# Hybrid mixer of gated convolutions and attention with a routed expert layer

A Trainium2 kernel in raw Bass, and a series of changes to it. Each change is traced through the code, then its result is given.

The kernel streams weights in halves of 2048 columns: ACT copies each half to a rounded `hi`, the DVE subtracts to get `lo`, and the PE multiplies with both and adds one to `half_used`. A dense loop over `DENSE` halves makes the mixer result `x2` and is followed by routing. Each expert `step` then gathers tokens for the 64 slots of each expert of the next pair through banks 6 and 7 into `xeT`, forms the gate product in `G0` (bank 4) and the up product in `G1` (bank 5), folds both, and, after the first step, runs the `down` products of the pair before. `step(0, 0)` and `step(0, 1)` are straight-line code, and later turns run in a `Fori` loop whose bound is read from `loops`. Counting semaphores order the engines throughout: `half_used` and `lo_made` guard the weight buffers, while `slotted`, `put_made`, `xeT_made` and their like guard the PSUM banks.

## The inputs

The reference program's inputs, by name, type and shape:

~~~text
x: float32 [1, 256, 1024]
mem: float32 [1, 256, 1024]
mix_norm_g: float32 [1, 1024]
mem_norm_g: float32 [1, 1024]
w_in: float32 [1, 1024, 9216]
b_gate: float32 [1, 3072]
conv_a_w: float32 [1, 3, 1024]
w_out_a: float32 [1, 1024, 1024]
b_glu: float32 [1, 2048]
conv_b_w: float32 [1, 31, 1024]
conv_b_b: float32 [1, 1024]
ln_b_g: float32 [1, 1024]
ln_b_b: float32 [1, 1024]
w_out_b: float32 [1, 1024, 1024]
b_out_b: float32 [1, 1024]
w_kv: float32 [1, 1024, 2048]
w_out_x: float32 [1, 1024, 1024]
w_o: float32 [1, 1024, 1024]
ffn_norm_g: float32 [1, 1024]
w_group: float32 [1, 1024, 4]
b_group: float32 [1, 4]
w_router: float32 [1, 1024, 32]
b_router: float32 [1, 32]
w_gate_up: float32 [1, 32, 1024, 1024]
w_down: float32 [1, 32, 512, 1024]
final_norm_g: float32 [1024]
~~~

## The kernel

This version passes the check below. Parts that the changes do not touch are left out, as marked.

~~~python
import concourse.bass as bass
from concourse import mybir
from contextlib import ExitStack
D = 1024
T = 256
P = 128
KT = D // P
TT = T // P
HEADS = 4
HEAD_DIM = D // HEADS
TAPS_A = 3
TAPS_B = 31
GROUPS = 4
EPG = 8
E = GROUPS * EPG
FF = 512
EPS = 1e-6
SLOTS = 64
MAX_ROUNDS = T // SLOTS
PAIRS = E // 2
TURNS = PAIRS // 2
STEP = 12
HALF = 2048
UNIT = 2 * HALF
RAW = 6
RAW_DENSE = 4
CONV = 3
BIG = 1.0e30
COL = {}
# ... lines 30 to 34 left out
N_COLS = _at
CST = {}
# ... lines 37 to 40 left out
N_CST = _at
UNITS = []
# ... lines 43 to 51 left out
N_UNITS = len(UNITS)
DENSE = 2 * N_UNITS
FIRST = {}
for _u, (_name, _, _) in enumerate(UNITS):
    FIRST.setdefault(_name, 2 * _u)
K_SPLIT = ("v", "w_o")
RING = 6
LOOPED = 12
# ... lines 60 to 63 left out
ACT = mybir.ActivationFunctionType
ALU = mybir.AluOpType
AX = mybir.AxisListType
def hybrid_moe_kernel(nc, x, mem, w_dense, w_experts, w_route, cols, rows, consts, out):
    ctx = ExitStack()
    with ctx:
        base = (nc.sbuf_base + 63) // 64 * 64
        def at(name, offset, shape, dt=f32):
            return nc.alloc_sbuf_tensor_at(name, [P] + shape, dt, offset=base + offset)
        KB = 1024
# ... lines 74 to 93 left out
        gate = at("gate", B0 + 8 * KB, [KT, T])
        zT = at("zT", B0 + 8 * KB, [KT, T])
        conv = at("conv", B0 + 16 * KB, [KT, T])
        x_again = at("x_again", B0 + 16 * KB, [TT, D])
        lo_last = at("lo_last", B0 + 8 * KB, [HALF], r32)
        hi_last = at("hi_last", B0 + 16 * KB, [HALF], r32)
        u_sb = at("u_sb", B0 + 24 * KB, [KT, T])
        x_sb = at("x_sb", B0 + 24 * KB, [TT, D])
        z_sb = at("z_sb", B0 + 24 * KB, [TT, D])
        hT = at("hT", B0, [4, 2, 2 * SLOTS], r32)
        y_hi = at("y_hi", B0 + 4 * KB, [D], r32)
        y_lo = [at("y_lo0", A0 + 14 * KB, [FF], r32), at("y_lo1", B0 + 30 * KB, [FF], r32)]
        gu_sb = at("gu_sb", B0 + 24 * KB, [2 * FF])
        silu_sb = at("silu_sb", B0 + 28 * KB, [4, 2, SLOTS])
        h_sb = silu_sb
        x3 = at("x3", B0 + 24 * KB, [TT, D])
        S0 = B0 + 32 * KB
        pick2 = at("pick2", S0, [2, TT, 3 * SLOTS], bf16)
        put = at("put", A0 + 12 * KB, [2, T], r32)
        ident_bf = at("ident_bf", S0 + 2 * KB, [P], bf16)
        fold2 = at("fold2", S0 + 2 * KB + 512, [2, SLOTS])
        minus_ident = at("minus_ident", S0 + 4 * KB, [P], r32)
        part = at("part", S0, [2, T])
        square_out = at("square_out", S0, [512])
        ln_mean = at("ln_mean", S0 + 2 * KB, [T])
        ln_rstd = at("ln_rstd", S0 + 3 * KB, [T])
        S1 = S0 + 5 * KB
        cst = at("cst", S1, [N_CST])
        S2 = S1 + (4 * N_CST + 63) // 64 * 64
        col = at("col", S2, [N_COLS])
        S3 = S2 + (4 * N_COLS + 63) // 64 * 64
        route_w = at("route_w", S3, [(KT + 1) * (GROUPS + E)])
        wr = route_w[:, 0:KT * (GROUPS + E)].rearrange("p (k n) -> p k n", n=GROUPS + E)
        br = route_w[:, KT * (GROUPS + E):(KT + 1) * (GROUPS + E)]
# ... lines 128 to 135 left out
        ps = ctx.enter_context(nc.psum_tensor("ps", [P, 8, 512], f32))
        def c_(name):
            return cst[:, CST[name][0]:CST[name][1]]
        ident, ones, before, fold = c_("ident"), c_("ones"), c_("before"), c_("fold")
        def vec(name, c, k=0):
            a = COL[name] + k * KT + c
            return col[:, a:a + 1]
        def sem(name):
            return ctx.enter_context(nc.semaphore(name))
# ... lines 145 to 158 left out
            sem, ("scored", "score_max", "exps", "prob_made", "probs_turned", "probsT_made", "attended", "att_hi", "att_lo"))
        conv_step, ln_sum, ln_centred, ln_square, ln_sumsq, ln_var, ln_root, ln_scaled, b_silu, b_hi, b_lo = map(
            sem, ("conv_step", "ln_sum", "ln_centred", "ln_square", "ln_sumsq", "ln_var", "ln_root", "ln_scaled", "b_silu", "b_hi", "b_lo"))
        x2_made, z_made, z_part0, z_rest, z_part1, z_part2, zT_turned, zT_made, logits_done = map(
            sem, ("x2_made", "z_made", "z_part0", "z_rest", "z_part1", "z_part2", "zT_turned", "zT_made", "logits_done"))
        route_for_exp, route_exp, member_made, ranked, rank_made = map(
            sem, ("route_for_exp", "route_exp", "member_made", "ranked", "rank_made"))
        loops_made, comb_made = sem("loops_made"), sem("comb_made")
        pick_made, put_made, gathered, xeT_hi, xeT_made = map(sem, ("pick_made", "put_made", "gathered", "xeT_hi", "xeT_made"))
        gate_out, up_out, slotted, comb_slot_made = map(sem, ("gate_out", "up_out", "slotted", "comb_slot_made"))
        fold2_made, gate_folded, up_folded = map(sem, ("fold2_made", "gate_folded", "up_folded"))
        silu_made, h_made, h_hi, h_lo = map(sem, ("silu_made", "h_made", "h_hi", "h_lo"))
        xeT_rest, y_rest = sem("xeT_rest"), sem("y_rest")
        y_hi_made, y_lo_made, combined = map(sem, ("y_hi_made", "y_lo_made", "combined"))
        sumsq3, out_made, stored = map(sem, ("sumsq3", "out_made", "stored"))
        last_hi, last_lo = sem("last_hi"), sem("last_lo")
        ident_made, w_o_done, inverses, pool_chain = map(sem, ("ident_made", "w_o_done", "inverses", "pool_chain"))
        dve_chain, warm_ready, warm_used = map(sem, ("dve_chain", "warm_ready", "warm_used"))
        ln_mean_made, ln_rstd_made, conv_summed, squares_summed = map(
            sem, ("ln_mean_made", "ln_rstd_made", "conv_summed", "squares_summed"))
        X2_BANK = (6, 0, 1, 0)
        LOGIT_BANK = (7, 6)
        Y = [ps[:, b, :] for b in range(4)]
        G0, G1 = ps[:, 4, :], ps[:, 5, :]
        DN = [ps[:, 6, :], ps[:, 7, :]]
        def sums(t):
            return ps[:, 2 * t:2 * t + 2, :].rearrange("p a b -> p (a b)")
        def raw_slot(u):
            return (u + 2) % RAW_DENSE, u // RAW_DENSE
        RAW_BASE = [0] * RAW
        for u in range(N_UNITS):
            RAW_BASE[raw_slot(u)[0]] += 1
        def expert_slot(m):
            return (m + 4) % RAW
        def raw_flat(slot, h):
            return raw[:, slot, h * HALF:(h + 1) * HALF]
        def raw_half(slot, h):
            return raw_flat(slot, h).rearrange("p (a b) -> p a b", b=T)
        def conv_half(buf, N):
            return buf[:, N % CONV, :].rearrange("p (a b) -> p a b", b=T)
        def expert_half(buf, N):
            fourth = hi_last if buf is hi else lo_last
            return fourth[:, :] if N % (CONV + 1) == CONV else buf[:, N % (CONV + 1), :]
        NL = GROUPS + E
# ... lines 203 to 211 left out
        def wide(a, n):
            return a.rearrange("p (t o) -> p t o", o=1).to_broadcast([P, TT, n])
        def gathered_view():
            return ps[:, 6:8, :].rearrange("p a (c x s) -> p (a c) x s", x=2, s=SLOTS)
        block = ctx.enter_context(nc.Block())
# ... lines 217 to 235 left out
            def load(slot, parity, j, q):
                sp.dma_start(raw[:, slot, :].rearrange("p (a n) -> p a n", a=1), experts[parity, q, :, bass.ds(j, 1), :])\
                    .then_inc(raw_loaded[slot], 16)
            def lo_of(m):
                return DENSE + 2 * (m - RAW) + 2
# ... lines 241 to 279 left out
            def pool_link(ins):
                pool_steps[0] += 1
                ins.then_inc(pool_chain, 1)
                pool.wait_ge(pool_chain, pool_steps[0])
# ... lines 284 to 296 left out
        def stage_of(n):
            name = UNITS[n // 2][0]
            g = UNITS[n // 2][2] % D // 512
            return name, 2 * g + n % 2
        @block.scalar
        def _(act):
            def make_hi(N, slot, loaded, h):
# ... lines 304 to 307 left out
                if N >= CONV:
                    act.wait_ge(half_used, N - (CONV - 1))
                return nc.scalar.activation(conv_half(hi, N), raw_half(slot, h), ACT.Copy)
            def dense_hi(N):
# ... lines 312 to 342 left out
            def mem_parts(pair_):
                for c in (2 * pair_, 2 * pair_ + 1):
                    act.wait_ge(memT_turned, pair_ + 1)
                    nc.scalar.activation(inB[:, 0, c, :], ps[:, 6 + pair_ % 2, (c % 2) * T:(c % 2 + 1) * T],
                                         ACT.Copy, scale=vec("mem_g", c)).then_inc(mem_hi, 1)
# ... lines 348 to 354 left out
            def turned_probs(h):
                act.wait_ge(probs_turned, h + 1)
                nc.scalar.activation(probsT[:, h, :, :].rearrange("p a b -> p (a b)"), ps[:, 6 + h % 2, :],
                                     ACT.Copy).then_inc(probsT_made, 1)
            def attention_hi(h):
                act.wait_ge(attended, h + 1)
                nc.scalar.activation(inB[:, 0, 2 * h:2 * h + 2, :].rearrange("p a b -> p (a b)"),
                                     ps[:, 6 + h % 2, :], ACT.Copy).then_inc(att_hi, 1)
            def ln_squares():
                for h in range(2):
                    act.wait_ge(ln_centred, h + 1)
                    nc.scalar.activation(u_sb[:, 4 * h:4 * h + 4, :], conv[:, 4 * h:4 * h + 4, :],
                                         ACT.Square).then_inc(ln_square, 1)
# ... lines 368 to 375 left out
            def branch_b_hi():
                act.wait_ge(b_silu, KT)
                act.dma_start(x_again[:, :, :], x.rearrange("(t p) d -> p t d", p=P)).then_inc(xagain_loaded, 16)
                act.wait_ge(half_used, FIRST["out_x"] + 4)
                nc.scalar.activation(inB[:, 0, :, :], u_sb[:, :, :], ACT.Copy).then_inc(b_hi, 1)
            def expert_xeT(i, par):
                act.wait_ge(gathered, i + 1)
                nc.scalar.activation(xeT[:, par, :, :, 0:SLOTS], gathered_view(), ACT.Copy).then_inc(xeT_hi, 1)
            def x2_square(g, t):
                act.wait_ge(x2_made, 2 * g + t + 1)
                act.wait_ge(sumsq, 4 + 2 * g + t)
                nc.scalar.activation(square_out[:, :], x2[:, t, 512 * g:512 * g + 512], ACT.Square,
                                     accum_out=stat[:, 2 * t + g:2 * t + g + 1]).then_inc(sumsq, 1)
            def x2_turned(c2):
                act.wait_ge(zT_turned, c2 + 1)
                for k in range(2):
                    nc.scalar.activation(zT[:, 2 * c2 + k, :], ps[:, X2_BANK[c2], k * T:(k + 1) * T], ACT.Copy,
                                         scale=vec("ffn_g", 2 * c2 + k)).then_inc(zT_made, 1)
            def load_ffn_row():
                act.wait_ge(half_used, FIRST["w_o"])
                act.dma_start(ffn_row[:, :], rows[0:1, :].to_broadcast([P, D])).then_inc(ffn_loaded, 16)
            F = FIRST
# ... lines 398 to 409 left out
            for n in range(DENSE):
# ... lines 411 to 413 left out
                if name in ("glu_value", "glu_gate", "gate0", "gate1", "gate2", "a_value", "q", "k"):
                    act.wait_ge(half_used, n + 1)
                if name in ("glu_value", "glu_gate"):
                    dst = u_sb if name == "glu_value" else gate
# ... lines 418 to 437 left out
                elif name in ("a_value", "q", "k"):
                    dst, made = {"a_value": (a_mid, a_value), "q": (qT, q_made), "k": (kT, k_made)}[name]
                    nc.scalar.activation(dst[:, two, :].rearrange("p a b -> p (a b)"), bank, ACT.Copy).then_inc(made, 1)
                    act.wait_ge(made, q4 + 1)
                    act.sem_inc(bank_free[b], 1)
                elif name == "a_b":
                    act.wait_ge(a_prod, q4 + 1)
                    nc.scalar.activation(inB[:, 0, two, :], gate[:, two, :], ACT.Copy).then_inc(a_hi, 1)
                elif name == "v" and n % 2 == 1:
                    act.wait_ge(half_used, n + 1)
                    g = q4 // 2
                    for t in range(TT):
                        nc.scalar.activation(v_sb[:, t, 512 * g:512 * g + 512], ps[:, (n - 1 + t) % RING, :],
                                             ACT.Copy).then_inc(bank_free[(n - 1 + t) % RING], 1)
                    for t in range(TT):
                        act.wait_ge(bank_free[(n - 1 + t) % RING], n // RING + 1)
                    act.sem_inc(v_made, 1)
                elif name == "out_b":
                    act.wait_ge(merged_all, q4 + 1)
                    nc.scalar.activation(inA[:, 0, two, :], merged[:, two, :], ACT.Copy).then_inc(merged_hi, 1)
                if n + 3 <= DENSE + 1:
                    dense_hi(n + 3)
                for work in extra.get(n, ()):
                    work()
            def expert_hi(j, at_half, k):
                m, N0 = (at_half + k) // 2, DENSE + at_half + k
                slot = expert_slot(m)
                act.wait_ge(raw_loaded[slot], 32 * j + 16 * (RAW_BASE[slot] + 1 + m // RAW))
                act.wait_ge(half_used, 2 * STEP * j + (N0 - CONV))
                nc.scalar.activation(expert_half(hi, N0), raw_flat(slot, k % 2), ACT.Copy).then_inc(hi_made, 1)
            x2_square(1, 0)
            act.wait_ge(warm_used, 1)
# ... lines 470 to 475 left out
            for t in range(TT):
                act.wait_ge(z_made, t + 1)
                nc.scalar.activation(z_parts[:, 0, t, :], z_sb[:, t, :], ACT.Copy).then_inc(z_part0, 1)
            act.wait_ge(route_for_exp, 1)
            nc.scalar.activation(R["g_exp"], R["g_exp"], ACT.Exp).then_inc(route_exp, 1)
            act.wait_ge(z_rest, 1)
            nc.scalar.activation(z_parts[:, 1, 0, :], z_sb[:, 0, :], ACT.Copy).then_inc(z_part1, 1)
            dense_hi(DENSE + 2)
            act.wait_ge(z_rest, 2)
            nc.scalar.activation(z_parts[:, 1, 1, :], z_sb[:, 1, :], ACT.Copy).then_inc(z_part1, 1)
            act.wait_ge(route_for_exp, 2)
            nc.scalar.activation(R["diff"], R["diff"], ACT.Exp).then_inc(route_exp, 1)
            act.wait_ge(x2_made, 4)
            expert_hi(0, 0, 3)
            nc.scalar.activation(ident_bf[:, :], ident, ACT.Copy).then_inc(ident_made, 1)
            nc.scalar.activation(minus_ident[:, :], ident, ACT.Copy, scale=-1.0).then_inc(ident_made, 1)
            expert_xeT(0, 0)
            def expert_xeT_lo(i, par):
                act.wait_ge(xeT_rest, i)
                nc.scalar.activation(xeT[:, par, :, :, SLOTS:2 * SLOTS], gathered_view(), ACT.Copy).then_inc(xeT_made, 1)
            def y_out_lo(count):
                act.wait_ge(y_rest, count)
                for g in range(2):
                    nc.scalar.activation(y_lo[g][:, :], DN[g], ACT.Copy).then_inc(y_lo_made, 1)
            def y_out(used):
                act.wait_ge(half_used, used)
                nc.scalar.activation(y_hi[:, :], ps[:, 6:8, :].rearrange("p a b -> p (a b)"), ACT.Copy).then_inc(y_hi_made, 1)
            def hT_hi(count):
                act.wait_ge(h_made, count)
                nc.scalar.activation(hT[:, :, :, 0:SLOTS], h_sb[:, :, :, :], ACT.Copy).then_inc(h_hi, 1)
            def step(j, r):
                start = isinstance(j, int) and j == 0 and r == 0
                i = 2 * j + r
                at_half = 0 if start else STEP * r - 4
                used = 2 * STEP * j + (DENSE + at_half)
                def more(*halves):
                    for k in halves:
                        expert_hi(j, at_half, k)
                if start:
                    more(4, 5, 6)
                else:
                    more(2)
                    if not isinstance(j, int):
                        y_out(used)
                    more(3, 4)
                    act.wait_ge(half_used, used)
                    hT_hi(i)
                    more(5, 6)
                    if not isinstance(j, int):
                        y_out_lo(i - 1)
                act.wait_ge(half_used, used + 4)
                if not start:
                    act.wait_ge(gate_folded, i)
                nc.scalar.activation(gu_sb[:, 0:FF], G0, ACT.Copy).then_inc(gate_out, 1)
                if start:
                    more(7)
                    act.wait_ge(comb_made, 1)
                    act.wait_ge(loops_made, 1)
                else:
                    more(7, 8)
                expert_xeT(i + 1, (r + 1) % 2)
                act.wait_ge(comb_slot_made, i + 1)
                act.wait_ge(slotted, i + 1)
                nc.scalar.activation(put[:, r, :], G0[:, T:2 * T], ACT.Copy).then_inc(put_made, 1)
                if start:
                    more(8)
                more(9)
                expert_xeT_lo(i + 1, (r + 1) % 2)
                if not start:
                    more(10)
                act.wait_ge(half_used, used + 8)
                if not start:
                    act.wait_ge(up_folded, i)
                nc.scalar.activation(gu_sb[:, FF:2 * FF], G1, ACT.Copy, scale=comb_slot[:, r:r + 1]).then_inc(up_out, 1)
                if not start:
                    more(11)
                act.wait_ge(gate_folded, i + 1)
                if not start:
                    act.wait_ge(h_lo, i)
                nc.scalar.activation(silu_sb[:, :, :, :].rearrange("p f x s -> p (f x s)"), G0, ACT.Silu).then_inc(silu_made, 1)
                if not start:
                    more(12, 13)
            step(0, 0)
            step(0, 1)
            act.wait_ge(loops_made, 1)
            last_turn = nc.scalar.value_load(loops[0:1, 0:1], min_val=TURNS - 1, max_val=MAX_ROUNDS * TURNS - 1)
            with act.Fori(1, last_turn + 1) as j:
                step(j, 0)
                step(j, 1)
            act.wait_ge(half_used, 2 * STEP * last_turn + (DENSE + 2 * STEP - 4))
            hT_hi(2 * last_turn + 2)
            y_out(2 * STEP * last_turn + (DENSE + 2 * STEP - 4))
            expert_hi(last_turn, 2 * STEP - 4, 2)
            y_out_lo(2 * last_turn + 1)
            expert_hi(last_turn, 2 * STEP - 4, 3)
            act.wait_ge(half_used, 2 * STEP * last_turn + (DENSE + 2 * STEP))
            for g in range(2):
                nc.scalar.activation(y_hi[:, g * 512:(g + 1) * 512], (G0, G1)[g], ACT.Copy).then_inc(last_hi, 1)
            nc.scalar.activation(stat[:, 23:24], stat[:, 23:24], ACT.Sqrt).then_inc(warm_used, 1)
            act.wait_ge(warm_used, 3)
# ... lines 576 to 582 left out
        def _(dve):
            chain = [0]
            def link(ins):
                chain[0] += 1
                ins.then_inc(dve_chain, 1)
                dve.wait_ge(dve_chain, chain[0])
            def make_lo(N, slot, h):
                dve.wait_ge(hi_made, N + 1)
                nc.vector.tensor_tensor(conv_half(lo, N), raw_half(slot, h), conv_half(hi, N).bitcast(f32),
                                        ALU.subtract).then_inc(lo_made, 1)
            def dense_lo(N):
                if N < DENSE:
                    make_lo(N, raw_slot(N // 2)[0], N % 2)
                else:
                    make_lo(N, expert_slot((N - DENSE) // 2), N % 2)
            roots = [0]
            def rstd(sums, mean, rooted, r):
                roots[0] += 1
                nc.vector.tensor_scalar(stat[:, mean:mean + 2], stat[:, sums:sums + 2], 1.0 / D, EPS,
                                        ALU.mult, ALU.add).then_inc(meansq, 1)
                dve.wait_ge(root, roots[0])
                link(nc.vector.reciprocal(stat[:, r:r + 2], stat[:, rooted:rooted + 2]))
# ... lines 605 to 618 left out
            def mem_scale():
                dve.wait_ge(sumsq, 4)
                dve.wait_ge(warm_used, 1)
                rstd(2, 8, 10, 22)
                for t in range(TT):
                    nc.vector.tensor_scalar(mem_sb[:, t, :], mem_sb[:, t, :], stat[:, 22 + t:23 + t], None,
                                            ALU.mult).then_inc(scaled, 1)
            def mem_parts(pair_):
                for c in (2 * pair_, 2 * pair_ + 1):
                    dve.wait_ge(mem_hi, 2 * pair_ + 2)
                    nc.vector.scalar_tensor_tensor(inB[:, 1, c, :], ps[:, 6 + pair_ % 2, (c % 2) * T:(c % 2 + 1) * T],
                                                   vec("mem_g", c), inB[:, 0, c, :].bitcast(f32), ALU.mult,
                                                   ALU.subtract).then_inc(mem_lo, 1)
            def softmax_max(h):
# ... lines 633 to 636 left out
                link(nc.vector.tensor_reduce(m, ps[:, 6 + h % 2, :].rearrange("p (t m) -> p t m", t=TT), AX.X,
                                             ALU.max, negate=True))
                nc.vector.tensor_scalar(m, m, HEAD_DIM ** -0.5, None, ALU.mult).then_inc(score_max, 1)
            def softmax_norm(h):
                dve.wait_ge(exps, 2 * h + 2)
# ... lines 642 to 646 left out
            def attention_lo(h):
                dve.wait_ge(att_hi, h + 1)
                nc.vector.tensor_tensor(inB[:, 1, 2 * h:2 * h + 2, :].rearrange("p a b -> p (a b)"),
                                        ps[:, 6 + h % 2, :],
                                        inB[:, 0, 2 * h:2 * h + 2, :].rearrange("p a b -> p (a b)").bitcast(f32),
                                        ALU.subtract).then_inc(att_lo, 1)
# ... lines 653 to 666 left out
            def all_channels(a):
                return a.rearrange("p (o t) -> p o t", o=1).to_broadcast([P, KT // 2, T])
            def over_tiles(a):
                return a.rearrange("p c t -> p t c")
            def conv_sum():
                dve.wait_ge(conv_step, TAPS_B * KT)
                nc.vector.tensor_reduce(ln_rstd[:, :], over_tiles(conv[:, :, :]), AX.X, ALU.add).then_inc(conv_summed, 1)
            def square_sum():
                dve.wait_ge(ln_square, 2)
                dve.wait_ge(ln_centred, 2)
                nc.vector.tensor_reduce(ln_mean[:, :], over_tiles(u_sb[:, :, :]), AX.X, ALU.add).then_inc(squares_summed, 1)
            def ln_centre():
                dve.wait_ge(ln_sum, 1)
                nc.vector.tensor_scalar(ln_mean[:, :], ps[:, 6, 0:T], 1.0 / D, None, ALU.mult).then_inc(ln_mean_made, 1)
                dve.wait_ge(ln_mean_made, 1)
                for h in range(2):
                    nc.vector.tensor_tensor(conv[:, 4 * h:4 * h + 4, :], conv[:, 4 * h:4 * h + 4, :],
                                            all_channels(ln_mean[:, :]), ALU.subtract).then_inc(ln_centred, 1)
            def ln_variance():
                dve.wait_ge(ln_sumsq, 1)
                nc.vector.tensor_scalar(ln_rstd[:, :], ps[:, 7, 0:T], 1.0 / D, EPS, ALU.mult, ALU.add).then_inc(ln_var, 1)
# ... lines 688 to 695 left out
            def branch_b_lo():
                dve.wait_ge(b_hi, 1)
                nc.vector.tensor_tensor(inB[:, 1, :, :], u_sb[:, :, :], inB[:, 0, :, :].bitcast(f32),
                                        ALU.subtract).then_inc(b_lo, 1)
            F = FIRST
# ... lines 701 to 714 left out
            for n in range(DENSE):
# ... lines 716 to 760 left out
                elif name == "w_o" and n % 2 == 1:
# ... lines 762 to 764 left out
                    for t in range(TT):
                        if t == 0:
                            dve.wait_ge(w_o_done, g + 1)
                        else:
                            dense_lo(n + 2)
                            dve.wait_ge(half_used, n + 1)
                        nc.vector.tensor_tensor(x2[:, t, 512 * g:512 * g + 512], ps[:, (n - 1 + t) % RING, :],
                                                x_again[:, t, 512 * g:512 * g + 512], ALU.add).then_inc(x2_made, 1)
# ... lines 773 to 786 left out
                if name in taps:
                    conv_taps(taps[name][q4])
            def expert_lo(j, at_half, k):
                m, N0 = (at_half + k) // 2, DENSE + at_half + k
                dve.wait_ge(hi_made, 2 * STEP * j + (N0 + 1))
                nc.vector.tensor_tensor(expert_half(lo, N0), raw_flat(expert_slot(m), k % 2),
                                        expert_half(hi, N0).bitcast(f32), ALU.subtract).then_inc(lo_made, 1)
# ... lines 794 to 813 left out
            def is_low(hot, t, n):
                return nc.vector.tensor_scalar(hot[:, t, :], hot[:, t, :], low[:, t:t + 1], None, ALU.is_equal)
# ... lines 816 to 839 left out
            for t in range(TT):
                dve.wait_ge(z_rest, t + 1)
                dve.wait_ge(z_part1, t + 1)
                nc.vector.tensor_tensor(z_parts[:, 2, t, :], z_sb[:, t, :], z_parts[:, 1, t, :],
                                        ALU.subtract).then_inc(z_part2, 1)
            def xeT_lo(i, par):
                dve.wait_ge(xeT_hi, i + 1)
                nc.vector.tensor_tensor(xeT[:, par, :, :, SLOTS:2 * SLOTS], gathered_view(),
                                        xeT[:, par, :, :, 0:SLOTS].bitcast(f32), ALU.subtract).then_inc(xeT_made, 1)
            def make_pick(par, q):
                slots = c_("slot_row")[:, 0:SLOTS].rearrange("p (t x s) -> p t x s", t=1, x=1).to_broadcast([P, TT, 3, SLOTS])
                of_slot = rank_tab[:, :, q, :].rearrange("p t o (x c) -> p t (o x) c", c=1).to_broadcast([P, TT, 3, SLOTS])
                nc.vector.tensor_tensor(pick2[:, par, :, :].rearrange("p t (x s) -> p t x s", s=SLOTS), slots, of_slot, ALU.is_equal).then_inc(pick_made, 1)
            dve.wait_ge(route_exp, 1)
            link(nc.vector.tensor_reduce(p_g, g_exp, AX.X, ALU.add))
# ... lines 855 to 863 left out
            link(ins)
            nc.vector.tensor_scalar(rank_tab[:, :, 0:PAIRS, :], rank4, -1.0, None, ALU.add).then_inc(rank_made, 1)
            dve.wait_ge(rank_made, 1)
            make_pick(0, slice(0, 1))
# ... lines 868 to 875 left out
            link(nc.vector.tensor_reduce(stat[:, 12:13], ps[:, 5, 2 * PAIRS:3 * PAIRS], AX.X, ALU.max))
            link(nc.vector.tensor_scalar(stat[:, 13:14], stat[:, 12:13], float(SLOTS), float(TURNS), ALU.is_gt, ALU.mult))
            for r in range(2, MAX_ROUNDS):
                link(nc.vector.tensor_scalar(stat[:, 14:15], stat[:, 12:13], float(SLOTS * r), float(TURNS), ALU.is_gt, ALU.mult))
                link(nc.vector.tensor_tensor(stat[:, 13:14], stat[:, 13:14], stat[:, 14:15], ALU.add))
            nc.vector.tensor_scalar(loops[:, 0:1], stat[:, 13:14], float(TURNS - 1), None, ALU.add).then_inc(loops_made, 1)
            def hT_lo(count):
                dve.wait_ge(h_made, count)
                dve.wait_ge(h_hi, count)
                nc.vector.tensor_tensor(hT[:, :, :, SLOTS:2 * SLOTS], h_sb[:, :, :, :], hT[:, :, :, 0:SLOTS].bitcast(f32),
                                        ALU.subtract).then_inc(h_lo, 1)
            def slot_weights(i, par):
                dve.wait_ge(slotted, i + 1)
                parts = G0[:, 0:8].rearrange("p (x k) -> p x k", x=2)
                nc.vector.tensor_tensor(fold2[:, :, :],
                                        fold.rearrange("p (o s) -> p o s", o=1).to_broadcast([P, 2, SLOTS]),
                                        parts[:, :, 3:4].to_broadcast([P, 2, SLOTS]), ALU.mult).then_inc(fold2_made, 1)
                nc.vector.tensor_reduce(comb_slot[:, par:par + 1], parts[:, :, 0:3], AX.XY, ALU.add).then_inc(comb_slot_made, 1)
            def y_out_lo(g, bank, done):
                nc.vector.tensor_tensor(y_lo[g][:, :], bank, y_hi[:, g * 512:(g + 1) * 512].bitcast(f32),
                                        ALU.subtract).then_inc(done, 1)
            def step(j, r):
                first = isinstance(j, int)
                i = 2 * j + r
                start = first and i == 0
                at_half = 0 if start else STEP * r - 4
                def more(*halves):
                    for k in halves:
                        expert_lo(j, at_half, k)
                if start:
                    more(4, 5, 6, 7)
                else:
                    more(2)
                    more(3, 4)
                    hT_lo(i)
                    more(5, 6, 7, 8)
                slot_weights(i, r)
                if start:
                    more(8)
                more(9)
                make_pick(r, slice(r + 2, r + 3) if first else bass.ds(2 * j + (r + 2), 1))
                if not start:
                    more(10, 11, 12)
                dve.wait_ge(silu_made, i + 1)
                dve.wait_ge(up_folded, i + 1)
                if not start:
                    dve.wait_ge(h_lo, i)
                up = G1[:, 0:4 * SLOTS].rearrange("p (f o s) -> p f o s", o=1, s=SLOTS).to_broadcast([P, 4, 2, SLOTS])
                nc.vector.tensor_tensor(h_sb[:, :, :, :], silu_sb[:, :, :, :], up, ALU.mult).then_inc(h_made, 1)
                if not start:
                    more(13)
            step(0, 0)
# ... lines 928 to 935 left out
            expert_lo(last_turn, 2 * STEP - 4, 3)
            dve.wait_ge(half_used, 2 * STEP * last_turn + (DENSE + 2 * STEP))
            for g in range(2):
                dve.wait_ge(last_hi, g + 1)
                y_out_lo(g, (G0, G1)[g], last_lo)
            dve.wait_ge(sumsq3, 2)
# ... lines 942 to 947 left out
        def _(pe):
            mm = nc.tensor.matmul
            pe.wait_ge(cst_loaded, 16)
            def turn(dst_bank, src, done):
                for k in range(2):
                    for t in range(TT):
                        last = nc.tensor.transpose(ps[:, dst_bank, k * T + t * P:k * T + (t + 1) * P], src(t, k), ident)
                last.then_inc(done, 1)
# ... lines 956 to 958 left out
            def x2_turn(c2):
                pe.wait_ge(x2_made, 2 * (c2 // 2) + 2)
                if c2 == 3:
                    pe.wait_ge(zT_made, 4)
                turn(X2_BANK[c2], lambda t, k: x2[:, t, (2 * c2 + k) * P:(2 * c2 + k + 1) * P], zT_turned)
            def columns(N, acts, arriving=False):
                w_hi, w_lo = conv_half(hi, N), conv_half(lo, N)
                for c in range(2):
                    dst = ps[:, N % RING, c * T:(c + 1) * T]
                    for k in range(KT):
# ... lines 969 to 972 left out
                        last = mm(dst, w_lo[:, k, c * P:(c + 1) * P], acts[:, 0, k, :], start=False, stop=(k == KT - 1))
                last.then_inc(half_used, 1)
            def contraction(N, acts, tile_done=None, between=lambda: None):
                h = N % 2
                w_hi = hi[:, N % CONV, :].rearrange("p (k n) -> p k n", n=512)
                w_lo = lo[:, N % CONV, :].rearrange("p (k n) -> p k n", n=512)
                for t in range(TT):
# ... lines 980 to 988 left out
                    if t == 0:
                        between()
                last.then_inc(half_used, 1)
            for N in range(RING):
                pe.wait_ge(lo_made, N + 1)
# ... lines 994 to 1033 left out
            def mem_turn(c2):
                if c2 >= 2:
                    pe.wait_ge(mem_lo, 2 * (c2 - 2) + 2)
                turn(6 + c2 % 2, lambda t, k: mem_sb[:, t, (2 * c2 + k) * P:(2 * c2 + k + 1) * P], memT_turned)
            def channel_sum(bank, tile_sum, ready, done):
                pe.wait_ge(ready, 1)
                mm(ps[:, bank, 0:T], ones, tile_sum, start=True, stop=True).then_inc(done, 1)
            def logits(g):
                if g == 0:
# ... lines 1043 to 1052 left out
            F = FIRST
# ... lines 1054 to 1088 left out
            def seed(b):
                g = b % 2
                mm(Y[b], ident, x2[:, b // 2, g * 512:(g + 1) * 512], start=True, stop=False,
                   skip_group_check=True)
# ... lines 1093 to 1099 left out
            mm(ps[:, 5, 2 * PAIRS:3 * PAIRS], ones, either[:, 0, :], start=True, stop=False)
            mm(ps[:, 5, 2 * PAIRS:3 * PAIRS], ones, either[:, 1, :], start=False, stop=True).then_inc(ranked, 1)
            def gather(i, par, tiles=range(KT)):
                pe.wait_ge(pick_made, i + 1)
                for c in tiles:
                    dst = ps[:, 6 + c // 4, c % 4 * 2 * SLOTS:(c % 4 + 1) * 2 * SLOTS]
                    for k in range(3 * TT):
                        part_, t = k // TT, k % TT
                        if isinstance(i, int) and i == 0 and c == 0:
                            pe.wait_ge((z_part0, z_part1, z_part2)[part_], t + 1)
                        last = mm(dst, z_parts[:, part_, t, c * P:(c + 1) * P],
                                  pick2[:, par, t, 0:2 * SLOTS],
                                  start=(k == 0 and c % 4 == 0), stop=(k == 3 * TT - 1), skip_group_check=True)
                if c == KT - 1:
                    last.then_inc(gathered, 1)
            def gate_or_up(j, at_half, k, par):
                N = DENSE + at_half + k
                pe.wait_ge(lo_made, 2 * STEP * j + (N + 1))
                dst = G0 if k < 4 else G1
                for kt in range(4):
                    for w in (hi, lo):
                        last = mm(dst, xeT[:, par, 4 * (k % 2) + kt, k // 2 % 2, :], expert_half(w, N)[:, kt * 512:(kt + 1) * 512],
                                  start=(k % 4 == 0 and kt == 0 and w is hi),
                                  stop=(k % 4 == 3 and kt == 3 and w is lo), skip_group_check=True)
                last.then_inc(half_used, 1)
            def down(j, at_half, k, x, DN=DN):
                N = DENSE + at_half + k
                h = k % 2
                pe.wait_ge(lo_made, 2 * STEP * j + (N + 1))
                for kt in range(2):
                    for w in (hi, lo):
                        for g in range(2):
                            a = kt * D + g * 512
                            last = mm(DN[g], hT[:, 2 * h + kt, x, :], expert_half(w, N)[:, a:a + 512],
                                      start=(x == 0 and h == 0 and kt == 0 and w is hi),
                                      stop=(x == 1 and h == 1 and kt == 1 and w is lo), skip_group_check=True)
                last.then_inc(half_used, 1)
            def combine(par, tiles=range(TT)):
                for t in tiles:
                    for g in range(2):
                        for y in (y_hi[:, g * 512:(g + 1) * 512], y_lo[g][:, :]):
                            last = mm(Y[2 * t + g], put[:, par, t * P:(t + 1) * P], y,
                                      start=False, stop=False, skip_group_check=True)
                    last.then_inc(combined, 1)
            def y_remainder(count):
                pe.wait_ge(y_hi_made, count)
                for g in range(2):
                    last = mm(DN[g], minus_ident[:, :], y_hi[:, g * 512:(g + 1) * 512], start=False, stop=True,
                              skip_group_check=True)
                last.then_inc(y_rest, 1)
            def xeT_remainder(i, par):
                pe.wait_ge(xeT_hi, i + 1)
                for a in range(2):
                    last = mm(DN[a], minus_ident[:, :],
                              xeT[:, par, 4 * a:4 * a + 4, :, 0:SLOTS].rearrange("p c x s -> p (c x) s"),
                              start=False, stop=True, skip_group_check=True)
                last.then_inc(xeT_rest, 1)
            seed(2)
            gather(0, 0)
            seed(3)
            def step(j, r, q):
                first = isinstance(j, int)
                i = 2 * j + r
                start = first and i == 0
                at_half = 0 if start else STEP * r - 4
                pe.wait_ge(xeT_made, i + 1)
                if not start:
                    pe.wait_ge(silu_made, i)
                gate_or_up(j, at_half, 0, r)
                gate_or_up(j, at_half, 1, r)
                gate_or_up(j, at_half, 2, r)
                if not first:
                    y_remainder(i - 1)
                gate_or_up(j, at_half, 3, r)
                if not first:
                    pe.wait_ge(put_made, i - 1)
                    pe.wait_ge(y_lo_made, 2 * i - 2)
                    combine(r, (0,))
                if not start:
                    pe.wait_ge(h_made, i)
                else:
                    pe.wait_ge(loops_made, 1)
                gate_or_up(j, at_half, 4, r)
                if not first:
                    combine(r, (1,))
                gather(i + 1, (r + 1) % 2, (0, 1, 2))
                gate_or_up(j, at_half, 5, r)
                gather(i + 1, (r + 1) % 2, (3, 4, 5, 6, 7))
                pe.wait_ge(gate_out, i + 1)
                def picked(t, x):
                    return pick2[:, r, t, x * SLOTS:(x + 2) * SLOTS]
                for t in range(TT):
                    if start and t == 0:
                        pe.wait_ge(comb_made, 1)
                        pe.wait_ge(ident_made, 1)
                    for x in range(2):
                        mm(G0[:, 0:8], picked(t, x),
                           comb[:, t, :, :].rearrange("p (x q) k -> p x q k", x=2)[:, :, q, :].rearrange("p x o k -> p x (o k)"),
                           start=(t == 0 and x == 0), stop=(t == TT - 1 and x == 1), skip_group_check=True)
                for t in range(TT):
                    for x in range(2):
                        last = mm(G0[:, T + t * P:T + (t + 1) * P], picked(t, x), ident_bf[:, :],
                                  start=(x == 0), stop=(x == 1), skip_group_check=True)
                last.then_inc(slotted, 1)
                gate_or_up(j, at_half, 6, r)
                if start:
                    pe.wait_ge(ident_made, 2)
                xeT_remainder(i + 1, (r + 1) % 2)
                gate_or_up(j, at_half, 7, r)
                pe.wait_ge(fold2_made, i + 1)
                pe.wait_ge(comb_slot_made, i + 1)
                pe.wait_ge(put_made, i + 1)
                for f in range(FF // P):
                    last = mm(G0[:, f * 2 * SLOTS:(f + 1) * 2 * SLOTS], gu_sb[:, f * P:(f + 1) * P],
                              fold2[:, :, :].rearrange("p x s -> p (x s)"), start=True, stop=True, skip_group_check=True)
                last.then_inc(gate_folded, 1)
                if not start:
                    pe.wait_ge(xeT_made, i + 2)
                    pe.wait_ge(h_lo, i)
                    down(j, at_half, 8, 0)
# ... lines 1220 to 1240 left out
            down(last_turn, 2 * STEP - 4, 2, 1, (G0, G1))
            pe.wait_ge(put_made, 2 * last_turn + 1)
            pe.wait_ge(y_lo_made, 4 * last_turn + 2)
            combine(0)
            down(last_turn, 2 * STEP - 4, 3, 1, (G0, G1))
            pe.wait_ge(put_made, 2 * last_turn + 2)
            pe.wait_ge(last_lo, 2)
            combine(1)
def kernel(x, mem, mix_norm_g, mem_norm_g, w_in, b_gate, conv_a_w, w_out_a, b_glu,
# ... lines 1250 to 1254 left out
    def per_channel(v):
        return np.asarray(v).reshape(-1, P).T
    consts = np.zeros((P, N_CST), np.float32)
    def put_const(name, values):
        consts[:, CST[name][0]:CST[name][1]] = values
# ... lines 1260 to 1267 left out
    def unit(name, matrix, c0):
        w = np.asarray(matrices[matrix][0])[:, c0:c0 + 512].reshape(KT, P, 512)
        if name in K_SPLIT:
            return w.transpose(1, 0, 2).reshape(P, UNIT)
        return w.reshape(KT, P, 2, T).transpose(1, 2, 0, 3).reshape(P, UNIT)
# ... lines 1273 to 1287 left out
    for name, a in arrays.items():
        a = np.ascontiguousarray(a)
        feeds[f"in_{name}"] = a
        args.append(nc.dram_tensor(f"in_{name}", a.shape, mybir.dt.from_np(a.dtype), kind="ExternalInput").ap())
    out = nc.dram_tensor("out", (T, D), f32, kind="ExternalOutput").ap()
# ... lines 1293 to 1295 left out
~~~

## The check

Each version is built for the chip and then run in the instruction-level simulator with its race detector on. The run must end, and the outputs must be finite and agree with the reference within bounds. A version can fail by a data race (a PSUM bank conflict among them), a semaphore race, a deadlock, NaN or inf, wrong values, a read of memory that it has not written, or a refusal by the build. The simulator fills memory that was never written with NaN and refuses most reads of bytes that still belong to an earlier tile.

## Change 1, to the kernel above

This one passes the check and is taken as given; a later change starts from it.

~~~diff
--- before.py
+++ after.py
@@ -109,10 +109,11 @@
         x3 = at("x3", B0 + 24 * KB, [TT, D])
         S0 = B0 + 32 * KB
         pick2 = at("pick2", S0, [2, TT, 3 * SLOTS], bf16)
-        put = at("put", A0 + 12 * KB, [2, T], r32)
         ident_bf = at("ident_bf", S0 + 2 * KB, [P], bf16)
-        fold2 = at("fold2", S0 + 2 * KB + 512, [2, SLOTS])
-        minus_ident = at("minus_ident", S0 + 4 * KB, [P], r32)
+        fold2 = at("fold2", S0 + 2 * KB + 256, [2, SLOTS])
+        put_parts = at("put_parts", S0 + 2 * KB + 768, [2, 8 + T], r32)
+        put = put_parts[:, :, 8:8 + T]
+        minus_ident = at("minus_ident", S0 + KB + 512, [P], r32)
         part = at("part", S0, [2, T])
         square_out = at("square_out", S0, [512])
         ln_mean = at("ln_mean", S0 + 2 * KB, [T])
~~~

## Change 2, on top of change 1

~~~diff
--- before.py
+++ after.py
@@ -515,36 +515,34 @@
                 if start:
                     more(4, 5, 6)
                 else:
-                    more(2)
+                    more(2, 3)
                     if not isinstance(j, int):
                         y_out(used)
-                    more(3, 4)
+                    more(4)
+                    if not isinstance(j, int):
+                        y_out_lo(i - 1)
+                    more(5, 6)
                     act.wait_ge(half_used, used)
                     hT_hi(i)
-                    more(5, 6)
-                    if not isinstance(j, int):
-                        y_out_lo(i - 1)
+                more(7)
                 act.wait_ge(half_used, used + 4)
                 if not start:
                     act.wait_ge(gate_folded, i)
                 nc.scalar.activation(gu_sb[:, 0:FF], G0, ACT.Copy).then_inc(gate_out, 1)
                 if start:
-                    more(7)
                     act.wait_ge(comb_made, 1)
                     act.wait_ge(loops_made, 1)
                 else:
-                    more(7, 8)
+                    more(8)
                 expert_xeT(i + 1, (r + 1) % 2)
+                act.wait_ge(slotted, i + 1)
+                nc.scalar.activation(put_parts[:, r, :], G0[:, 0:8 + T], ACT.Copy).then_inc(put_made, 1)
+                if start:
+                    more(8, 9)
+                else:
+                    more(9, 10)
+                act.wait_ge(half_used, used + 8)
                 act.wait_ge(comb_slot_made, i + 1)
-                act.wait_ge(slotted, i + 1)
-                nc.scalar.activation(put[:, r, :], G0[:, T:2 * T], ACT.Copy).then_inc(put_made, 1)
-                if start:
-                    more(8)
-                more(9)
-                expert_xeT_lo(i + 1, (r + 1) % 2)
-                if not start:
-                    more(10)
-                act.wait_ge(half_used, used + 8)
                 if not start:
                     act.wait_ge(up_folded, i)
                 nc.scalar.activation(gu_sb[:, FF:2 * FF], G1, ACT.Copy, scale=comb_slot[:, r:r + 1]).then_inc(up_out, 1)
@@ -886,8 +884,8 @@
                 nc.vector.tensor_tensor(hT[:, :, :, SLOTS:2 * SLOTS], h_sb[:, :, :, :], hT[:, :, :, 0:SLOTS].bitcast(f32),
                                         ALU.subtract).then_inc(h_lo, 1)
             def slot_weights(i, par):
-                dve.wait_ge(slotted, i + 1)
-                parts = G0[:, 0:8].rearrange("p (x k) -> p x k", x=2)
+                dve.wait_ge(put_made, i + 1)
+                parts = put_parts[:, par, 0:8].bitcast(f32).rearrange("p (x k) -> p x k", x=2)
                 nc.vector.tensor_tensor(fold2[:, :, :],
                                         fold.rearrange("p (o s) -> p o s", o=1).to_broadcast([P, 2, SLOTS]),
                                         parts[:, :, 3:4].to_broadcast([P, 2, SLOTS]), ALU.mult).then_inc(fold2_made, 1)
@@ -906,13 +904,14 @@
                 if start:
                     more(4, 5, 6, 7)
                 else:
-                    more(2)
-                    more(3, 4)
-                    hT_lo(i)
-                    more(5, 6, 7, 8)
+                    more(2, 3)
+                    more(4, 5, 6, 7, 8)
+                xeT_lo(i + 1, (r + 1) % 2)
                 slot_weights(i, r)
                 if start:
                     more(8)
+                else:
+                    hT_lo(i)
                 more(9)
                 make_pick(r, slice(r + 2, r + 3) if first else bass.ds(2 * j + (r + 2), 1))
                 if not start:
@@ -1148,13 +1147,6 @@
                     last = mm(DN[g], minus_ident[:, :], y_hi[:, g * 512:(g + 1) * 512], start=False, stop=True,
                               skip_group_check=True)
                 last.then_inc(y_rest, 1)
-            def xeT_remainder(i, par):
-                pe.wait_ge(xeT_hi, i + 1)
-                for a in range(2):
-                    last = mm(DN[a], minus_ident[:, :],
-                              xeT[:, par, 4 * a:4 * a + 4, :, 0:SLOTS].rearrange("p c x s -> p (c x) s"),
-                              start=False, stop=True, skip_group_check=True)
-                last.then_inc(xeT_rest, 1)
             seed(2)
             gather(0, 0)
             seed(3)
@@ -1168,24 +1160,24 @@
                     pe.wait_ge(silu_made, i)
                 gate_or_up(j, at_half, 0, r)
                 gate_or_up(j, at_half, 1, r)
-                gate_or_up(j, at_half, 2, r)
                 if not first:
                     y_remainder(i - 1)
-                gate_or_up(j, at_half, 3, r)
+                gate_or_up(j, at_half, 2, r)
                 if not first:
                     pe.wait_ge(put_made, i - 1)
                     pe.wait_ge(y_lo_made, 2 * i - 2)
                     combine(r, (0,))
+                gate_or_up(j, at_half, 3, r)
+                if not first:
+                    combine(r, (1,))
+                gather(i + 1, (r + 1) % 2, (0, 1, 2, 3))
                 if not start:
                     pe.wait_ge(h_made, i)
                 else:
                     pe.wait_ge(loops_made, 1)
                 gate_or_up(j, at_half, 4, r)
-                if not first:
-                    combine(r, (1,))
-                gather(i + 1, (r + 1) % 2, (0, 1, 2))
+                gather(i + 1, (r + 1) % 2, (4, 5, 6, 7))
                 gate_or_up(j, at_half, 5, r)
-                gather(i + 1, (r + 1) % 2, (3, 4, 5, 6, 7))
                 pe.wait_ge(gate_out, i + 1)
                 def picked(t, x):
                     return pick2[:, r, t, x * SLOTS:(x + 2) * SLOTS]
@@ -1199,13 +1191,10 @@
                            start=(t == 0 and x == 0), stop=(t == TT - 1 and x == 1), skip_group_check=True)
                 for t in range(TT):
                     for x in range(2):
-                        last = mm(G0[:, T + t * P:T + (t + 1) * P], picked(t, x), ident_bf[:, :],
+                        last = mm(G0[:, 8 + t * P:8 + (t + 1) * P], picked(t, x), ident_bf[:, :],
                                   start=(x == 0), stop=(x == 1), skip_group_check=True)
                 last.then_inc(slotted, 1)
                 gate_or_up(j, at_half, 6, r)
-                if start:
-                    pe.wait_ge(ident_made, 2)
-                xeT_remainder(i + 1, (r + 1) % 2)
                 gate_or_up(j, at_half, 7, r)
                 pe.wait_ge(fold2_made, i + 1)
                 pe.wait_ge(comb_slot_made, i + 1)
~~~

The change has the DVE make the low part of `xeT` with `xeT_lo`, copies the slot weights and `put` together into `put_parts`, and reorders `step` on three engines. Two things are to be checked: whether the reordered waits of ACT, DVE and PE form no cycle, and whether `put_parts` gives `slot_weights` and `combine` the values each needs until its last read.

ACT and the DVE still make halves 2 to 13 once per later step, and `expert_hi` for half k waits for `half_used` at `used + k - 3`. `y_out` needs only earlier steps. The PE reaches `y_remainder` after halves 0 and 1, split in the step before, so `y_out_lo` and then `combine` proceed. `h_made` at `i` and `pick_made` at `i + 2` also come from the step before. Halves 3 and 4 release the copies of 7 and 8. `gathered` precedes half 5, and `slotted` follows it. The DVE's waits on `xeT_hi` and `put_made` are met by ACT before ACT waits on `comb_slot_made`. `hT_lo` follows `slot_weights`, and ACT and the PE wait on its `h_lo` only later in the step. `minus_ident` is now first read in `y_remainder`, behind a `y_hi_made` that ACT raises after making it. No circle closes.

The PE fills `G0` columns 0 to 263 before `slotted`. One ACT copy moves them to row `r`, and the fold into `G0` waits on `put_made`, so in `step` ACT alone reads bank 4. `slot_weights` reads columns 0 to 7 after `put_made`, and its reads end before `comb_slot_made`. Row `r` is rewritten two steps later, behind a `slotted` that follows `combine(r, (1,))`; the skill's TensorE page says matmuls complete in program order.

Verdict: it passes the check.

Result: the version passed the check.

## Change 3, on top of change 2

~~~diff
--- before.py
+++ after.py
@@ -109,11 +109,10 @@
         x3 = at("x3", B0 + 24 * KB, [TT, D])
         S0 = B0 + 32 * KB
         pick2 = at("pick2", S0, [2, TT, 3 * SLOTS], bf16)
+        put = at("put", A0 + 12 * KB, [2, T], r32)
         ident_bf = at("ident_bf", S0 + 2 * KB, [P], bf16)
-        fold2 = at("fold2", S0 + 2 * KB + 256, [2, SLOTS])
-        put_parts = at("put_parts", S0 + 2 * KB + 768, [2, 8 + T], r32)
-        put = put_parts[:, :, 8:8 + T]
-        minus_ident = at("minus_ident", S0 + KB + 512, [P], r32)
+        fold2 = at("fold2", S0 + 2 * KB + 512, [2, SLOTS])
+        minus_ident = at("minus_ident", S0 + 4 * KB, [P], r32)
         part = at("part", S0, [2, T])
         square_out = at("square_out", S0, [512])
         ln_mean = at("ln_mean", S0 + 2 * KB, [T])
@@ -169,7 +168,7 @@
         gate_out, up_out, slotted, comb_slot_made = map(sem, ("gate_out", "up_out", "slotted", "comb_slot_made"))
         fold2_made, gate_folded, up_folded = map(sem, ("fold2_made", "gate_folded", "up_folded"))
         silu_made, h_made, h_hi, h_lo = map(sem, ("silu_made", "h_made", "h_hi", "h_lo"))
-        xeT_rest, y_rest = sem("xeT_rest"), sem("y_rest")
+        y_rest = sem("y_rest")
         y_hi_made, y_lo_made, combined = map(sem, ("y_hi_made", "y_lo_made", "combined"))
         sumsq3, out_made, stored = map(sem, ("sumsq3", "out_made", "stored"))
         last_hi, last_lo = sem("last_hi"), sem("last_lo")
@@ -491,9 +490,6 @@
             nc.scalar.activation(ident_bf[:, :], ident, ACT.Copy).then_inc(ident_made, 1)
             nc.scalar.activation(minus_ident[:, :], ident, ACT.Copy, scale=-1.0).then_inc(ident_made, 1)
             expert_xeT(0, 0)
-            def expert_xeT_lo(i, par):
-                act.wait_ge(xeT_rest, i)
-                nc.scalar.activation(xeT[:, par, :, :, SLOTS:2 * SLOTS], gathered_view(), ACT.Copy).then_inc(xeT_made, 1)
             def y_out_lo(count):
                 act.wait_ge(y_rest, count)
                 for g in range(2):
@@ -536,7 +532,7 @@
                     more(8)
                 expert_xeT(i + 1, (r + 1) % 2)
                 act.wait_ge(slotted, i + 1)
-                nc.scalar.activation(put_parts[:, r, :], G0[:, 0:8 + T], ACT.Copy).then_inc(put_made, 1)
+                nc.scalar.activation(put[:, r, :], G0[:, T:2 * T], ACT.Copy).then_inc(put_made, 1)
                 if start:
                     more(8, 9)
                 else:
@@ -884,8 +880,8 @@
                 nc.vector.tensor_tensor(hT[:, :, :, SLOTS:2 * SLOTS], h_sb[:, :, :, :], hT[:, :, :, 0:SLOTS].bitcast(f32),
                                         ALU.subtract).then_inc(h_lo, 1)
             def slot_weights(i, par):
-                dve.wait_ge(put_made, i + 1)
-                parts = put_parts[:, par, 0:8].bitcast(f32).rearrange("p (x k) -> p x k", x=2)
+                dve.wait_ge(slotted, i + 1)
+                parts = G0[:, 0:8].rearrange("p (x k) -> p x k", x=2)
                 nc.vector.tensor_tensor(fold2[:, :, :],
                                         fold.rearrange("p (o s) -> p o s", o=1).to_broadcast([P, 2, SLOTS]),
                                         parts[:, :, 3:4].to_broadcast([P, 2, SLOTS]), ALU.mult).then_inc(fold2_made, 1)
@@ -1191,7 +1187,7 @@
                            start=(t == 0 and x == 0), stop=(t == TT - 1 and x == 1), skip_group_check=True)
                 for t in range(TT):
                     for x in range(2):
-                        last = mm(G0[:, 8 + t * P:8 + (t + 1) * P], picked(t, x), ident_bf[:, :],
+                        last = mm(G0[:, T + t * P:T + (t + 1) * P], picked(t, x), ident_bf[:, :],
                                   start=(x == 0), stop=(x == 1), skip_group_check=True)
                 last.then_inc(slotted, 1)
                 gate_or_up(j, at_half, 6, r)
~~~

The change returns `put`, `fold2` and `minus_ident` to their former addresses, has `slot_weights` read `G0` after `slotted`, and removes `xeT_rest` and `expert_xeT_lo`. Two things are to be checked: whether ACT's copy to `put` and the DVE's `slot_weights` are ordered as two readers of bank `G0` must be, and whether the three buffers at those addresses overlap nothing in use at the same time.

The PE's slot matmuls fill columns 0 to 7 and `T` to `2 * T - 1` of `G0` and raise `slotted`. Two engines start from that count. ACT runs `act.wait_ge(slotted, i + 1)` and copies `G0[:, T:2 * T]` into `put`. The DVE runs `dve.wait_ge(slotted, i + 1)` and reads `G0[:, 0:8]` twice, for `fold2` and for `comb_slot`. `G0` is bank 4 on all 128 partitions.

In the version it starts from, `act.wait_ge(comb_slot_made, i + 1)` stands after the `put` copy, beside the wait on `used + 8`. The DVE no longer waits on `put_made`. Its last wait on ACT before those reads, `xeT_hi` in `xeT_lo`, is met by `expert_xeT`, which comes before the copy. So in `step(0, 0)` nothing orders the copy and the `tensor_reduce` into `comb_slot`. The skill's PSUM page counts two engines reading one bank and quadrant as a collision, even on different columns.

`put` ends at `A0 + 14 * KB`, where `y_lo0` begins. `fold2` ends at `S0 + 3 * KB` and `minus_ident` at `S0 + 4 * KB + 512`, before `cst`. The layout is that of the kernel above; the unordered reads of bank 4 decide.

Verdict: it fails with a data race.

Result: the version failed with a data race.

~~~text
PsumBankConflict: PSUM bank conflict (core 0): Activation READ(ps) and the earlier DVE READ(ps) both use PSUM bank 4, partitions 0-31, and nothing orders them: the earlier instruction is DVE instruction #505 and engine Activation is only synchronized with DVE instructions through #500. Two engines may not access one 2048-byte PSUM bank within the same 32-partition quadrant at the same time, reads included and whether or not their bytes overlap (here partitions 0-127 on DVE and 0-127 on Activation): the bank is one single-ported RAM per partition and the hardware does not arbitrate. On trn2 the NEFF runs to completion and NRT reports TRAINIUM_NC_ERROR_TYPE_PSUM_COLLISION (NRT_EXEC_COMPLETED_WITH_ERR, code 1004), a colliding read can return corrupted data and a colliding Activation or DVE write is mostly dropped; measured for every pairing of a PE write, an Activation read or write and a DVE read or write in one block, clean across quadrants and across banks. Order the two with a semaphore wait, or put them on different banks. (neuron-cc's scheduler fences such pairs, in a pass concourse does not run; Tile serializes the accesses to each PSUM bank.)
[cut]
~~~

## Change 4, to the kernel above

~~~diff
--- before.py
+++ after.py
@@ -1175,16 +1175,17 @@
                     pe.wait_ge(put_made, i - 1)
                     pe.wait_ge(y_lo_made, 2 * i - 2)
                     combine(r, (0,))
+                gate_or_up(j, at_half, 3, r)
+                if not first:
+                    combine(r, (1,))
+                gather(i + 1, (r + 1) % 2, (0, 1, 2, 3))
                 if not start:
                     pe.wait_ge(h_made, i)
                 else:
                     pe.wait_ge(loops_made, 1)
                 gate_or_up(j, at_half, 4, r)
-                if not first:
-                    combine(r, (1,))
-                gather(i + 1, (r + 1) % 2, (0, 1, 2))
+                gather(i + 1, (r + 1) % 2, (4, 5, 6, 7))
                 gate_or_up(j, at_half, 5, r)
-                gather(i + 1, (r + 1) % 2, (3, 4, 5, 6, 7))
                 pe.wait_ge(gate_out, i + 1)
                 def picked(t, x):
                     return pick2[:, r, t, x * SLOTS:(x + 2) * SLOTS]
~~~

In the PE's `step`, the change adds a `gate_or_up` call for half 3 after `combine(r, (0,))`, moves `combine(r, (1,))` before the wait on `h_made`, and regroups the `gather` tiles. Two things are to be checked: whether each step multiplies every half exactly once, as `half_used` and `G0` require, and whether all reads of bank 6 have ended when `gather` first writes it.

The unchanged line `gate_or_up(j, at_half, 3, r)` still stands before the `combine` block, and the added line calls half 3 again. Each call issues eight matmuls, four `kt` times `hi` and `lo`, into `G0`, bank 4, and adds one to `half_used`.

In `step(0, 0)` the first call for half 3 brings `half_used` to `DENSE + 4`. That meets ACT's `act.wait_ge(half_used, used + 4)`; `gate_folded` is skipped at the start, and ACT copies `G0` into `gu_sb`. On the PE `first` is true, so the second call follows at once, and its count of `lo_made` is already there. The PE's wait on `gate_out` comes only after half 5. Eight matmuls write bank 4 with nothing ordering them against ACT's read, which the skill's PSUM page gives as a collision. The doubled product in `G0` and a `half_used` one ahead are further faults, met after this one.

For bank 6, `xeT_made` at `i + 1` ends the reads of the previous gather, and `y_lo_made` at `2 * i - 2` ends those of `y_out` and `y_out_lo`. Both waits precede `gather`, so that place holds; the copy of `G0` races.

Verdict: it fails with a data race.

Result: the version failed with a data race.

~~~text
PsumBankConflict: PSUM bank conflict (core 0): Activation READ(ps) and the earlier PE WRITE(ps) both use PSUM bank 4, partitions 0-31, and nothing orders them: the earlier instruction is PE instruction #2899 and engine Activation is only synchronized with PE instructions through #2891. Two engines may not access one 2048-byte PSUM bank within the same 32-partition quadrant at the same time, reads included and whether or not their bytes overlap (here partitions 0-127 on PE and 0-127 on Activation): the bank is one single-ported RAM per partition and the hardware does not arbitrate. On trn2 the NEFF runs to completion and NRT reports TRAINIUM_NC_ERROR_TYPE_PSUM_COLLISION (NRT_EXEC_COMPLETED_WITH_ERR, code 1004), a colliding read can return corrupted data and a colliding Activation or DVE write is mostly dropped; measured for every pairing of a PE write, an Activation read or write and a DVE read or write in one block, clean across quadrants and across banks. Order the two with a semaphore wait, or put them on different banks. (neuron-cc's scheduler fences such pairs, in a pass concourse does not run; Tile serializes the accesses to each PSUM bank.)
[cut]
~~~
